# A change to a kernel

A Trainium2 kernel in raw Bass. Each change is traced through the code before it is run; then its result is given, and at the end why.

## The inputs

From the reference program:

~~~python
D_MODEL = 1024
BATCH = 1
SEQ = 512
DEPTH = 1
DEC_BATCH = 8
DEC_SEQ = 1
PAST_LEN = 2048
PAGE_SIZE = 128
H_A = 4
DK_A = 128
DV_A = 128
W_QK_A = H_A * DK_A
W_V_A = H_A * DV_A
C_CONV = 2 * W_QK_A + W_V_A
CONV_W = 4
CHUNK = 64
H_B = 8
HD_B = 64
W_B = H_B * HD_B
MOBA_BLOCK = 256
MOBA_TOPK = 3
Q_BLOCK = 64
ROPE_THETA = 500000.0
ROT_DIM = HD_B // 4
D_FF = 4 * D_MODEL
EPS = 1e-6
SPLIT_SIZES = (C_CONV, W_V_A, H_A, H_A, W_B, W_B, W_B, D_MODEL, D_MODEL)
N_IN = C_CONV + W_V_A + 2 * H_A + 3 * W_B + 2 * D_MODEL
F32 = jnp.float32
kernel_name = 'hybrid_gated_delta_moba_step'
_drawn_inputs = setup_inputs
def setup_inputs(seed: int = 0) -> dict:
    key = jax.random.key(seed)
    keys = jax.random.split(key, 20)
    n_pages = PAST_LEN // PAGE_SIZE
    n_pool = (DEC_BATCH * n_pages * 5) // 4
    def normal(k, shape, scale):
        return jax.random.normal(k, shape, F32) * scale
    def gain(k, shape):
        return 1.0 + normal(k, shape, 0.02)
    perm = jax.random.permutation(keys[4], n_pool)
    page_table = perm[:DEC_BATCH * n_pages].reshape(DEC_BATCH, n_pages).astype(jnp.int32)
    dt = jnp.exp(jax.random.uniform(keys[9], (DEPTH, H_A), F32, math.log(1e-3), math.log(1e-1)))
    return {
        'x_prompt': normal(keys[0], (BATCH, SEQ, D_MODEL), 1.0),
        'x_sample': normal(keys[1], (DEC_BATCH, DEC_SEQ, D_MODEL), 1.0),
        'cache_k': normal(keys[2], (DEPTH, n_pool, PAGE_SIZE, H_B, HD_B), 1.0),
        'cache_v': normal(keys[3], (DEPTH, n_pool, PAGE_SIZE, H_B, HD_B), 1.0),
        'page_table': page_table,
        'state_delta': normal(keys[5], (DEPTH, DEC_BATCH, H_A, DK_A, DV_A), 0.05),
        'state_conv': normal(keys[6], (DEPTH, DEC_BATCH, CONV_W - 1, C_CONV), 1.0),
        'norm1_w': gain(keys[7], (DEPTH, D_MODEL)),
        'w_in': normal(keys[8], (DEPTH, D_MODEL, N_IN), D_MODEL ** -0.5),
        'conv_w': normal(keys[10], (DEPTH, CONV_W, C_CONV), CONV_W ** -0.5),
        'a_log': jnp.log(jax.random.uniform(keys[11], (DEPTH, H_A), F32, 1.0, 16.0)),
        'dt_bias': dt + jnp.log(-jnp.expm1(-dt)),
        'delta_norm_w': gain(keys[12], (DEPTH, DV_A)),
        'w_proj_a': normal(keys[13], (DEPTH, W_V_A, D_MODEL), W_V_A ** -0.5),
        'w_proj_b': normal(keys[14], (DEPTH, W_B, D_MODEL), W_B ** -0.5),
        'w_out': normal(keys[15], (DEPTH, D_MODEL, D_MODEL), D_MODEL ** -0.5),
        'norm2_w': gain(keys[16], (DEPTH, D_MODEL)),
        'w_up': normal(keys[17], (DEPTH, D_MODEL, D_FF), D_MODEL ** -0.5),
        'w_down': normal(keys[18], (DEPTH, D_FF, D_MODEL), D_FF ** -0.5),
        'norm_f_w': gain(keys[19], (D_MODEL,)),
    }
def setup_inputs(seed=0):
    import zlib
    import numpy as np
    out = dict(_drawn_inputs(seed))
    spreads = {}
    factors = {'delta_norm_w': 65.478,
     'norm2_w': 9.353,
     'norm_f_w': 23.397,
     'cache_k': 4.447,
     'cache_v': 4.073}
    for name, (base, spread) in spreads.items():
        noise = np.random.default_rng([zlib.crc32(name.encode()), seed]).standard_normal(out[name].shape)
        drawn = base * np.exp(spread * noise) if base else spread * noise
        out[name] = jnp.asarray(drawn.astype(out[name].dtype))
    for name, factor in factors.items():
        out[name] = (out[name] * factor).astype(out[name].dtype)
    return out
~~~

## The kernel

This version passes the check below. Parts that the changes do not touch are left out, as marked.

~~~python
from contextlib import ExitStack
import numpy as np
import concourse.bass as bass
from concourse import mybir
ALU = mybir.AluOpType
ACT = mybir.ActivationFunctionType
AX = mybir.AxisListType
F32 = mybir.dt.float32
F32R = mybir.dt.float32r
I32 = mybir.dt.int32
U8 = mybir.dt.uint8
P = 128
DM = 1024
SEQ = 512
NS = 8
NT = SEQ + NS
KT = DM // P
# ... lines 18 to 20 left out
HA, DA = 4, 128
# ... lines 22 to 32 left out
CHUNK = 128
NCH = SEQ // CHUNK
# ... lines 35 to 59 left out
def delta_order():
    slots = [[(stage, c) for c in range(p, NCH, 2) for stage in STAGES] for p in range(2)]
    n = len(slots[0])
    order = []
    for i in range(n + LAG):
        if i < n:
            order.append(slots[0][i])
        if i >= LAG:
            order.append(slots[1][i - LAG])
    return order
GROUPS = NS * NPAGE // 2
ROUNDS = GROUPS // 2
U_C, U_Z, U_TURN = 13, 25, 7
# ... lines 73 to 94 stand in the diff
        fill[5 + half].append(("sm_kv", half))
        fill[6 + half].append(("sm_rows", half))
    for k in range(3):
# ... lines 98 to 104 stand in the diff
            if r == 15:
                fill[at + 2].append(("turn_values", 0))
    return fill
# ... lines 108 to 138 left out
def hybrid_step(nc, const_f, const_m, x_prompt, x_sample, cache_k, cache_v, page_table, state_delta, state_conv,
# ... lines 140 to 147 left out
    with ExitStack() as ctx:
        pos = [16512]
        def at(name, shape, dt=F32, offset=None):
# ... lines 151 to 176 left out
        ss = at("ss", [P, 8])
# ... lines 178 to 180 left out
        nbeta = at("nbeta", [P, 5, HA])
        gg = at("gg", [P, 5, HA])
        gt = at("gt", [P, 5, HA])
        gc = at("gc", [P, NCH, HA])
        egc = at("egc", [P, NCH, HA])
        glx = at("glx", [P, NCH, 2 * HA])
        ckb = at("ckb", [P, NCH, HA])
# ... lines 188 to 214 left out
        eps = at("eps", [P, 1])
# ... lines 216 to 259 left out
        An = at("An", [P, 2, HA, P], F32, d0 + 12288)
# ... lines 261 to 277 left out
        ps = ctx.enter_context(nc.psum_tensor("ps", [P, 8 * 512], F32))
        def bank(b, n=512, rows=P):
# ... lines 280 to 294 left out
        a_own, v_own, g_own = sem("a_own"), sem("v_own"), sem("g_own")
        w_split_hi, w_split_lo, unit_done = sem("w_split_hi"), sem("w_split_lo"), sem("unit_done")
        unit_out = sem("unit_out")
        names = """x_squares eps_set x_roots y_ready y_turned ht_turned ht_out xn_ready xh_out xl_out mq_turned mt_out mts_out vn_out rope_k
            k_prod k_red tap_out conv_out th_out silu_out tm_turned tm_out qk_turned qk_out att_sums att_max att_exp pt_turned
            pt_out att_pv onb_h_out onb_l_out sel_turned pv_done sq_out sq_red gb_sums
            dec_in dec_n dec_t gl_in gl_out q_scaled qg_scaled k_scaled k_ready q_turned qt_out qg_turned
            qgt_out ktr_turned kt_out kk_sums an_ready qk_sums qkt_ready eye_in d_ready e_turned e_out lv_q0 lv_q1 lv_q_out0 lv_q_out1
            lv_e0 lv_e1 lv_e_out0 lv_e_out1 lv_d0 lv_d1 lv_d_out0 lv_d_out1 wt_sums wt_out vn_sums vn_new o_sums s_sums s_out osq_out on_ms on_root
            on_ready on_turned on_gated ona_h_out ona_l_out bd_out sd_out gate_out mix_ready
            mh_out ml_out h_out sq2_out ssum_ready hx_h hx_l rel_out relsq_out uu_ready uh_out ul_out yt_turned
            hw_out yf_sums yf_root yf_inv ys_out ys_done y_act y_dve v_scaled vb_masked vb_turned att_norm att_turned""".split()
        S = {n: sem(n) for n in names}
        once = {
            "vector": """fw_out scr_out masks_out rope_q ba_out sp_in gate_ready gc_out own_out z_out0 z_out1
                z_out2 sm_ms ssr_in z_out3 sm_kq sm_bc sm_dlt sm_oms sel_red bias_ready lg_biased row_sums den_out
                sm_on sm_onl os_ready os_l inv_ready""".split(),
            "scalar": """sig_out sp_out egc_out sm_eg sm_tanh sm_sq ssr_out sm_rows0 sm_rows1 sm_osq tail_out0 tail_out1 tail_out2
                lg_exp own_exp sm_oroot sm_oh os_h""".split(),
# ... lines 314 to 324 left out
        def done(name):
            engine, i = once_at[name]
            return once_sem[engine], i + 1
# ... lines 328 to 348 left out
        def split_high(act, u, base=0):
# ... lines 350 to 353 left out
            act.activation(w_high[:, u % 2], w_raw[:, s], ACT.Copy).then_inc(S_hi, 1)
        def split_low(dve, u, base=0):
            dve.wait_ge(S_hi, base + (u + 1))
            dve.tensor_tensor(w_low[:, u % 2], w_raw[:, u % 4], w_high[:, u % 2].bitcast(F32),
                              ALU.subtract).then_inc(S_lo, 1)
# ... lines 359 to 391 left out
        def _(sp):
# ... lines 393 to 454 left out
            for g in range(groups, GROUPS):
                key_group(g)
                if g == groups + 1:
                    sp.wait_ge(S["pt_turned"], NA)
                    sp.wait_ge(S["att_pv"], NA)
                    sp.wait_ge(S["att_turned"], 4)
# ... lines 461 to 518 left out
        def _(g):
# ... lines 520 to 547 left out
            def new_row_taps():
                g.wait_ge(unit_out, U_C + NC12)
# ... lines 550 to 552 left out
                for i in range(CW - 1):
# ... lines 554 to 557 left out
                    else:
                        ins.then_inc(S["bd_out"], 1)
            def new_row_silu():
                g.wait_ge(*done("sm_tanh"))
                link(g.tensor_tensor(xp4[:, :, :, 0], xp4[:, :, :, 0], cvs[:], ALU.mult))
                g.tensor_tensor(cvs[:], cvs[:], xp4[:, :, :, 0], ALU.add).then_inc(S["bd_out"], 1)
            def new_row_factors():
                g.wait_ge(*done("sm_eg"))
                g.wait_ge(*done("gate_ready"))
                eye3 = bc(cf[0:NS, K_ID:K_ID + NS].rearrange("r (b o) -> r b o", o=1), [NS, NS, HA])
                g.tensor_tensor(bd64[:, 0:32].rearrange("r (b h) -> r b h", b=NS),
                                bc(eg8[:].rearrange("r (o h) -> r o h", o=1), [NS, NS, HA]), eye3, ALU.mult)\
# ... lines 570 to 575 stand in the diff
                if c >= 2:
                    g.wait_ge(S["o_sums"], c - 1)
                g.tensor_tensor(qkt[:, p], An[:, p], bc(cf[:, K_TRI:K_TRI + P].rearrange("p (o t) -> p o t", o=1), [P, HA, P]),
                                ALU.mult).then_inc(S["dec_t"], 1)
# ... lines 580 to 586 stand in the diff
                    behind[taken + keys_in_step(n)] = U_C + 2 + n // 2
                taken += keys_in_step(n)
# ... lines 589 to 600 stand in the diff
                    if b * 8 + r == 41:
# ... lines 602 to 607 stand in the diff
                        g.wait_ge(S_lo, behind[b * 8 + r])
                    g.wait_ge(kv_landed[r % 4], b * 64 + 32 * (r // 4 + 1))
# ... lines 610 to 615 left out
            for stage, c in delta_order():
                if stage == "decays" and c >= 2:
                    upper_decays(c)
                if stage == "turn":
# ... lines 620 to 624 left out
                    g.wait_ge(S["q_turned"], c + 1)
                    g.wait_ge(S["qg_scaled"], c + 1)
                    g.wait_ge(S["k_scaled"], c + 1)
# ... lines 628 to 633 stand in the diff
                        g.wait_ge(S["q_scaled"], c + 2)
                        g.tensor_tensor(q, q, wide(qks[:, c + 2, 0:HA]), ALU.mult).then_inc(S["q_scaled"], 1)
                        g.wait_ge(S["k_scaled"], c + 2)
                        g.tensor_tensor(k, k, wide(qks[:, c + 2, HA:]), ALU.mult).then_inc(S["k_scaled"], 1)
# ... lines 638 to 652 left out
        def _(act):
# ... lines 654 to 661 left out
            A(s1[:, 0:1], eps[:], ACT.Sqrt)
            for i, t in enumerate(TILES):
                n = P if t < 4 else NS
                act.wait_ge(x_landed[t], 16)
                A(junk[0:n, :], xin[0:n, t, :], ACT.Square, scale=DM ** -0.5, accum_out=ss[0:n, t:t + 1])\
                    .then_inc(S["x_squares"], 1)
                act.wait_ge(S["x_squares"], i + 1)
                A(rstd[0:n, t:t + 1], ss[0:n, t:t + 1], ACT.Sqrt, bias=eps[0:n]).then_inc(S["x_roots"], 1)
            act.wait_ge(S["xn_ready"], 1)
            A(xh[:, :, SEQ:NT], xn[:, 0, 0:KT * NS].rearrange("p (k b) -> p k b", k=KT), ACT.Copy)\
# ... lines 672 to 680 left out
            def kept_raw(i):
# ... lines 682 to 684 left out
                A(ht[:, 4 * part:4 * part + 4, t * P:t * P + n],
                  bank(7).rearrange("p (k c) -> p k c", k=4)[:, :, 0:n], ACT.Copy).then_inc(S["ht_out"], 1)
            def turned_out(m):
# ... lines 688 to 692 left out
                A(dst, src, ACT.Copy).then_inc(S["mt_out"], 1)
                A(mts[:, m * P:(m + 1) * P], bank(6, P, NS), ACT.Copy).then_inc(S["mts_out"], 1)
# ... lines 695 to 704 left out
            for u, (kind, j, _) in enumerate(UNITS1[:U_C]):
# ... lines 706 to 716 left out
                if kind in "qkv":
# ... lines 718 to 720 left out
                    A(mq[:, m % 2], mix_ps(u), ACT.Copy).then_inc(unit_out, 1)
                    if kind == "v":
                        act.wait_ge(unit_out, u + 1)
                        A(vnew_s[:, j], mq[:, m % 2, SEQ:NT], ACT.Copy).then_inc(S["vn_out"], 1)
                        act.wait_ge(S["vn_out"], j + 1)
                else:
                    A(baf[:], unit_ps(u % 2)[0:8, :], ACT.Copy).then_inc(unit_out, 1)
# ... lines 728 to 730 left out
                if u == 7:
                    act.wait_ge(*done("ba_out"))
                    A(beta[:], ba[:, :, 0:HA], ACT.Tanh, scale=0.5).then_inc(*did("sig_out"))
# ... lines 734 to 736 left out
                    A(gt[:], gt[:], ACT.Ln, bias=1.0).then_inc(*did("sp_out"))
                if U_TURN <= u:
                    head_out(u - U_TURN + u // 12)
                if u == 12:
                    split_high(act, 14)
                    act.wait_ge(*done("gc_out"))
                    A(egc[:], gc[:], ACT.Exp).then_inc(*did("egc_out"))
            def conv_taps(m):
                act.wait_ge(unit_done, U_C + m + 1)
# ... lines 746 to 749 left out
                A(tail[:, m], woven_ps(m)[:, SEQ - 3:NT], ACT.Copy).then_inc(unit_out, 1)
            def conv_tanh(m):
                act.wait_ge(S["conv_out"], m + 1)
                act.wait_ge(unit_out, U_C + m + 1)
                A(woven_ps(m)[:, 0:SEQ], cvr[:, m % 2], ACT.Tanh).then_inc(S["th_out"], 1)
            def z_tanh(m):
                act.wait_ge(unit_done, U_C + m + 1)
                A(zs[:, m - NC12], woven_ps(m), ACT.Tanh, scale=0.5).then_inc(unit_out, 1)
            def turned_probs(n):
# ... lines 759 to 762 left out
                A(probt[:, n % 2, 0:M], bank(6, M), ACT.Copy).then_inc(S["pt_out"], 1)
# ... lines 764 to 772 left out
            def attention_high(c):
                act.wait_ge(S["att_turned"], c + 1)
                if c == 0:
                    act.wait_ge(stored_kv, 64)
                A(onb_h[:, :, c * P:(c + 1) * P], turn_bank.rearrange("p (t c) -> p t c", t=4),
                  ACT.Copy).then_inc(S["onb_h_out"], 1)
# ... lines 779 to 781 left out
            for n in range(NA):
# ... lines 783 to 794 left out
                if n % 2:
                    if 1 <= m <= NC12:
                        conv_turned_out(m - 1)
                    split_high(act, U_C + m + 2)
# ... lines 799 to 804 left out
                if n == 24:
                    A(eg8[:], gg[0:NS, 4, :], ACT.Exp).then_inc(*did("sm_eg"))
                if n == 26:
                    act.wait_ge(S["bd_out"], 1)
                    A(xp4[:, :, :, 0], cvs[:], ACT.Tanh).then_inc(*did("sm_tanh"))
                if n == 28:
                    act.wait_ge(S["bd_out"], 2)
# ... lines 812 to 825 left out
                        .then_inc(stored_kv, 16)
                if h == TURN_AT and q_t >= 1:
                    attention_high(q_t - 1)
# ... lines 829 to 839 stand in the diff
                    load_unit(act, u + 4)
                act.wait_ge(unit_done, u + 1)
                if n == 3:
                    act.wait_ge(*done("sm_kv1"))
# ... lines 844 to 849 stand in the diff
            for i, (stage, c) in enumerate(delta_order()):
                p, rep = c % 2, c // 2
                lv = int(stage[-1]) if stage[-1].isdigit() else 0
                n_lv = (LEVELS - 1) * rep + lv
                X, Y = (by_head(b) for b in slot_banks(p))
                if stage == "decays":
                    act.wait_ge(S["gb_sums"], c + 1)
                    if c >= 2:
                        act.wait_ge(S["ona_l_out"], c - 1)
                    A(glx[:, c, 0:HA], X[:, :, P - 1], ACT.Copy).then_inc(S["dec_in"], 1)
                    for h in range(HA):
                        last = A(An[:, p, h], X[:, h], ACT.Abs, scale=-1.0, bias=gc[:, c, h:h + 1])
                    last.then_inc(S["dec_in"], 1)
                    act.wait_ge(S["dec_in"], 2 * c + 2)
                    A(An[:, p], An[:, p], ACT.Exp, scale=-1.0).then_inc(S["dec_n"], 1)
                    act.wait_ge(S["gl_in"], c + 1)
                    A(glx[:, c], glx[:, c], ACT.Exp).then_inc(S["gl_out"], 1)
                elif stage == "turn":
                    act.wait_ge(S["q_turned"], c + 1)
                    A(Dm[:, p], X, ACT.Copy).then_inc(S["qt_out"], 1)
                    act.wait_ge(S["ktr_turned"], c + 1)
                    A(Em[:, p], Y, ACT.Copy).then_inc(S["kt_out"], 1)
                elif stage == "products":
                    act.wait_ge(S["qk_sums"], c + 1)
                    A(Dm[:, p], bc(ident.rearrange("p (o t) -> p o t", o=1), [P, HA, P]), ACT.Copy).then_inc(S["eye_in"], 1)
                elif stage == "start":
                    act.wait_ge(S["e_turned"], c + 1)
                    A(Em[:, p], Y, ACT.Copy).then_inc(S["e_out"], 1)
                    act.wait_ge(S["qg_turned"], c + 1)
                    A(qgt[:, p], X, ACT.Copy).then_inc(S["qgt_out"], 1)
                elif stage.startswith("left"):
                    if lv > 1:
                        act.wait_ge(S[f"lv_d{p}"], (LEVELS - 2) * rep + lv - 1)
                        if lv < LEVELS - 1:
                            A(Dm[:, p], Y, ACT.Copy).then_inc(S[f"lv_d_out{p}"], 1)
                        else:
                            A(Dm[0:64, p, :, 0:64], Y[0:64, :, 0:64], ACT.Copy).then_inc(S[f"lv_d_out{p}"], 1)
                    act.wait_ge(S[f"lv_q{p}"], n_lv)
                    if lv < LEVELS - 1:
                        A(sq_[p][:], X, ACT.Copy).then_inc(S[f"lv_q_out{p}"], 1)
                    else:
                        A(sq_[p][0:64, :, 64:P], X[0:64, :, 64:P], ACT.Copy).then_inc(S[f"lv_q_out{p}"], 1)
                elif stage == "inverse_k":
                    act.wait_ge(S["wt_sums"], c + 1)
                    A(Dm[:, p], X, ACT.Copy).then_inc(S["wt_out"], 1)
                elif stage == "new_v":
                    act.wait_ge(S["vn_sums"], c + 1)
                    A(An[:, p], Y, ACT.Copy).then_inc(S["vn_new"], 1)
# ... lines 898 to 903 left out
                elif stage == "keep_out":
# ... lines 905 to 907 left out
                    A(ona_h[:, :, c * P:(c + 1) * P], An[:, p], ACT.Copy).then_inc(S["ona_h_out"], 1)
                for what, k in filled[i]:
                    if what == "gate" and k % 4 == 3:
                        gate(k // 4)
                    elif what == "sm_rows":
                        act.wait_ge(*done(f"sm_kv{k}"))
                        act.wait_ge(S["k_prod"], 40)
                        A(srow[:, k], bank(6 + k, 512, S_ROWS), ACT.Copy).then_inc(*did(f"sm_rows{k}"))
# ... lines 916 to 918 left out
                    elif what == "sm_oroot":
                        act.wait_ge(*done("sm_oms"))
                        A(sn[:], sn[:], ACT.Sqrt).then_inc(*did("sm_oroot"))
                    elif what == "sm_oh":
                        act.wait_ge(*done("sm_on"))
                        A(ona_h[:, :, SEQ:NT], sn[:].rearrange("p (h b) -> p h b", h=HA), ACT.Copy).then_inc(*did("sm_oh"))
                    elif what == "lg_exp":
                        act.wait_ge(*done("lg_biased"))
                        A(lg[:], lg[:], ACT.Exp, scale=ATT_SCALE).then_inc(*did("lg_exp"))
                        A(own[:], own[:], ACT.Exp, scale=ATT_SCALE).then_inc(*did("own_exp"))
                    elif what == "tail_out":
                        act.wait_ge(*done(f"tail_turned{k}"))
                        act.wait_ge(S["k_prod"], 24)
                        A(cst[:, 512 * k:512 * k + 512], bank(6, 512, 3 + NS), ACT.Copy).then_inc(*did(f"tail_out{k}"))
# ... lines 933 to 936 left out
            act.wait_ge(S["s_out"], NCH)
            act.dma_start(sd_prompt[0, 0].rearrange("h d e -> d h e"), st[:, NCH % 2]).then_inc(stored, 16)
            act.wait_ge(S["ona_l_out"], NCH)
# ... lines 940 to 942 left out
            A(onb_h[:, :, SEQ:NT], s4[:, 0:32].rearrange("p (c b) -> p c b", c=4), ACT.Copy).then_inc(*did("os_h"))
            gate(15)
            for j in range(8):
                split_high(act, U_MERGE + j + 2)
                act.wait_ge(S["mix_ready"], j + 1)
                A(mh[:, j], mx_[:], ACT.Copy, scale=0.5).then_inc(S["mh_out"], 1)
            for j in range(8):
# ... lines 950 to 954 left out
                A(xh[:, j], ht[:, j], ACT.Copy, scale=fw[:, R_N2 + j:R_N2 + j + 1]).then_inc(S["hx_h"], 1)
            def mlp(g, last=False):
                for i in range(16):
                    if 1 <= i <= 8:
                        act.wait_ge(S["uu_ready"], g * 8 + i)
                        A(mh[:, i - 1], uu[:, (i - 1) % 2], ACT.Copy).then_inc(S["uh_out"], 1)
# ... lines 961 to 967 left out
                    if last and i >= 8:
# ... lines 969 to 973 left out
                        A(hw[:, j], ht[:, j], ACT.Copy, scale=fw[:, R_NF + j:R_NF + j + 1]).then_inc(S["hw_out"], 1)
# ... lines 975 to 981 left out
            A(ys[:], ps[0:NS, 2048:2048 + DM], ACT.Copy).then_inc(S["ys_out"], 1)
            act.wait_ge(S["yf_sums"], 1)
            A(rstd[:, 0:4], ps[:, 0:4], ACT.Sqrt, bias=eps[:], scale=1.0 / DM).then_inc(S["yf_root"], 1)
            A(rstd[0:NS, 4:5], ps[0:NS, 4:5], ACT.Sqrt, bias=eps[0:NS], scale=1.0 / DM).then_inc(S["yf_root"], 1)
# ... lines 986 to 992 left out
        def _(v):
# ... lines 994 to 1061 left out
            def conv(m):
                v.wait_ge(S["tap_out"], m + 1)
                v.wait_ge(unit_out, U_C + m + 1)
# ... lines 1065 to 1077 left out
            def z_silu(m):
                v.wait_ge(unit_out, U_C + m + 1)
# ... lines 1080 to 1082 left out
            for u, (kind, j, _) in enumerate(UNITS1[:U_C]):
# ... lines 1084 to 1097 left out
                if u == 10:
                    v.wait_ge(*done("gc_sums"))
                    v.tensor_copy(gc[:].rearrange("p c h -> p (c h)"), bank(7, NCH * HA)).then_inc(*did("gc_out"))
# ... lines 1101 to 1104 left out
                if u == 8:
# ... lines 1106 to 1112 left out
                    TS(nbeta[:], beta[:], -1.0, None, ALU.mult).then_inc(*did("gate_ready"))
# ... lines 1114 to 1116 left out
            def attention_low(c):
                v.wait_ge(S["onb_h_out"], c + 1)
                TT(onb_l[:, :, c * P:(c + 1) * P], turn_bank.rearrange("p (t c) -> p t c", t=4),
                   onb_h[:, :, c * P:(c + 1) * P].bitcast(F32), ALU.subtract).then_inc(S["onb_l_out"], 1)
            def normalise_rows(q_t):
                v.wait_ge(S["att_exp"], HB * (q_t + 1))
                if q_t:
                    v.wait_ge(S["att_norm"], q_t)
                link(v.reciprocal(rrs[:], rs[:, HB * q_t:HB * (q_t + 1)]))
                if q_t:
                    v.wait_ge(S["att_turned"], q_t)
                v.wait_ge(S["att_pv"], HB * (q_t + 1))
                TT(att_n[:].rearrange("p (h d) -> p h d", h=HB), rows_bank.rearrange("p (h d) -> p h d", h=HB),
                   bc(rrs[:].rearrange("p (h o) -> p h o", o=1), [P, HB, DB]), ALU.mult).then_inc(S["att_norm"], 1)
            def maxima(n):
# ... lines 1132 to 1136 left out
                v.tensor_reduce(nbias[:, n % 3:n % 3 + 1], score_bank(n, N), AX.X, ALU.max, negate=True)\
# ... lines 1138 to 1141 left out
            for n in range(NA):
# ... lines 1143 to 1148 left out
                if n % 2 == 0 and n:
                    split_low(v, U_C + m + 2)
                if n == 0:
                    v.wait_ge(S["rope_k"], 4)
                    v.tensor_reduce(own[:], otmp[:].rearrange("b (h d) -> b h d", d=DB), AX.X, ALU.add)\
# ... lines 1154 to 1164 left out
                if n >= 25 and n % 2:
                    c = (n - 25) // 2
                    v.wait_ge(S["sq_out"], c + 1)
                    v.tensor_reduce(qks[:, c], sqc[:], AX.X, ALU.add).then_inc(S["sq_red"], 1)
                if h == NORM_AT and q_t >= 1:
                    normalise_rows(q_t - 1)
                if h == TURN_AT and q_t >= 1:
                    attention_low(q_t - 1)
            v.wait_ge(*done("sm_sums"))
            TS(sn2[:], bank(4, 64), EPS, None, ALU.add).then_inc(*did("sm_ms"))
            v.wait_ge(S["sq_red"], NCH)
# ... lines 1176 to 1190 stand in the diff
                link(TT(cvs[:, 0:8].rearrange("p t b -> p (t b)"), cvs[:, 0:8].rearrange("p t b -> p (t b)"), sn2[:], ALU.mult))
                link(TS(cvs[:, 0:4], cvs[:, 0:4], Q_SCALE, None, ALU.mult))
                link(v.tensor_copy(kq[:, :, 0].rearrange("p (b h) -> p b h", h=HA), cvs[:, 4:8].rearrange(by_token)))
# ... lines 1194 to 1198 left out
            def new_outputs():
# ... lines 1200 to 1206 left out
                link(TT(d, d, cvs[:, 8:12].rearrange(by_token), ALU.subtract))
# ... lines 1208 to 1210 left out
                link(TT(by_token4(so[:]), o, by_token4(sn[:]), ALU.subtract))
                TS(by_token4(dl[:]), d, -1.0, None, ALU.mult).then_inc(*did("sm_dlt"))
            def new_means():
                v.wait_ge(*done("sm_osum"))
                TS(sn[:], bank(7, 32), 1.0 / DA, EPS, ALU.mult, ALU.add).then_inc(*did("sm_oms"))
            def new_gated():
                v.wait_ge(*done("sm_oroot"))
                link(v.reciprocal(sn[:], sn[:]))
                link(TT(so[:], so[:], sn[:], ALU.mult))
                STT(sn[:].rearrange("p (h b) -> p h b", h=HA), so[:].rearrange("p (b h) -> p h b", h=HA),
                    fw[:, R_DN:R_DN + 1], zs[:, :, SEQ:NT], ALU.mult, ALU.mult).then_inc(*did("sm_on"))
            def new_low():
                v.wait_ge(*done("sm_oh"))
                TT(ona_l[:, :, SEQ:NT], sn[:].rearrange("p (h b) -> p h b", h=HA), ona_h[:, :, SEQ:NT].bitcast(F32),
                   ALU.subtract).then_inc(*did("sm_onl"))
            def reduce_pages():
                for half in range(2):
# ... lines 1228 to 1231 left out
                    if half:
                        ins.then_inc(*did("sel_red"))
# ... lines 1234 to 1268 left out
            def sum_rows():
                v.wait_ge(*done("lg_exp"))
                link(v.tensor_reduce(s1[:], lg[:].rearrange("p b h g -> p (b h) g"), AX.X, ALU.add))
                v.wait_ge(*done("own_exp"))
                TT(s2[0:NS, :].rearrange("r (b h) -> r b h", b=NS),
                   bc(own[:].rearrange("r (o h) -> r o h", o=1), [NS, NS, HB]),
                   bc(cf[0:NS, K_ID:K_ID + NS].rearrange("r (b o) -> r b o", o=1), [NS, NS, HB]), ALU.mult).then_inc(*did("row_sums"))
            def denominators():
                v.wait_ge(*done("den_sums"))
                link(v.tensor_copy(s3[:], bank(7, 128)[:, 64:128]))
                v.reciprocal(s4[:], bank(7, 64)).then_inc(*did("den_out"))
# ... lines 1280 to 1301 left out
            for i, (stage, c) in enumerate(delta_order()):
# ... lines 1303 to 1306 left out
                X, Y = (head4(x) for x in slot_banks(p))
                if stage == "sums":
                    if c < 2:
# ... lines 1310 to 1317 stand in the diff
                    v.wait_ge(S["kt_out"], c + 1)
                    v.wait_ge(S["kk_sums"], c + 1)
                    v.wait_ge(S["dec_t"], c + 1)
                    for h in range(HA):
                        ins = STT(An[:, p, h], Y[:, h], nbeta[:, c, h:h + 1], An[:, p, h],
# ... lines 1323 to 1325 left out
                    TT(qkt[:, p], X, qkt[:, p], ALU.mult).then_inc(S["qkt_ready"], 1)
                    v.wait_ge(S["eye_in"], c + 1)
                    v.wait_ge(S["an_ready"], c + 1)
                    v.copy_predicated(Dm[:, p], rows(cm[:, 0, 0]), An[:, p]).then_inc(S["d_ready"], 1)
# ... lines 1330 to 1338 left out
                elif stage == "new_state":
                    v.wait_ge(S["s_sums"], c + 1)
                    if c == 0:
                        v.tensor_copy(st[:, 1], X).then_inc(S["s_out"], 1)
                    else:
                        v.wait_ge(S["s_out"], c)
                        v.wait_ge(S["gl_out"], c + 1)
                        v.wait_ge(S["o_sums"], c)
                        for h in range(HA):
                            ins = STT(st[:, (c + 1) % 2, h], st[:, c % 2, h], glx[:, c, h:h + 1],
                                      X[:, h], ALU.mult, ALU.add)
                        ins.then_inc(S["s_out"], 1)
                elif stage == "normalise":
                    v.wait_ge(S["osq_out"], c + 1)
                    link(v.tensor_reduce(on_st[:, p], sq_[p][:], AX.X, ALU.add))
# ... lines 1354 to 1358 left out
                elif stage == "keep_out":
# ... lines 1360 to 1365 left out
                    TT(ona_l[:, :, c * P:(c + 1) * P], An[:, p], ona_h[:, :, c * P:(c + 1) * P].bitcast(F32),
                       ALU.subtract).then_inc(S["ona_l_out"], 1)
# ... lines 1368 to 1418 left out
            TT(onb_l[:, :, SEQ:NT], s4[:, 0:32].rearrange("p (c b) -> p c b", c=4), onb_h[:, :, SEQ:NT].bitcast(F32),
               ALU.subtract).then_inc(*did("os_l"))
# ... lines 1421 to 1491 left out
        def _(pe):
# ... lines 1493 to 1609 left out
            def gate(n, first=0, last=KT):
                u = U_GATE + n
                if first == 0:
                    pe.wait_ge(S_lo, u + 1)
                    if n < 2:
                        pe.wait_ge(*done(f"z_out{2 + n}"))
                    else:
                        pe.wait_ge(S["gate_out"], n if n < GATES_DELTA else n - 1)
                end = product(pe, u, gate_ps(n), xh[:, first:last], xl[:, first:last], range(first, last),
                              whole=KT, first=first)
                if last == KT:
                    end.then_inc(unit_done, 1)
# ... lines 1622 to 1654 left out
            def turn_rows_out(q_t):
                pe.wait_ge(S["att_norm"], q_t + 1)
                pe.wait_ge(S["pt_out"], min(NA, HB * (q_t + 1) + TURN_AT + 1))
                turn4(6, [att_n[:, t * P:(t + 1) * P] for t in range(4)]).then_inc(S["att_turned"], 1)
# ... lines 1659 to 1669 left out
            for n in range(NA):
# ... lines 1671 to 1684 left out
                if n % 2 and 3 <= n <= 2 * NC12 + 1:
                    turn_conv((n - 3) // 2)
                if n % HB == TURN_AT and n >= HB:
# ... lines 1688 to 1697 stand in the diff
                    last = tr(bank(6, rows=3 + NS)[:, t * P:(t + 1) * P], tail[:, 4 * k + t, :], ident)
                last.then_inc(*did(f"tail_turned{k}"))
            def spread_factors():
                pe.wait_ge(S["att_norm"], 4)
                pe.wait_ge(S["bd_out"], 4)
# ... lines 1703 to 1728 left out
            def turn_scores():
                pe.wait_ge(S["k_red"], GROUPS)
                pe.wait_ge(S["onb_l_out"], 4)
                pe.wait_ge(*done("sm_oms"))
# ... lines 1733 to 1738 left out
            def turn_pages():
                pe.wait_ge(*done("sel_red"))
# ... lines 1741 to 1749 left out
            def sum_weights():
                pe.wait_ge(*done("row_sums"))
# ... lines 1752 to 1755 left out
            def turn_values(q):
                pe.wait_ge(S["vb_masked"], masked(4 * q + 3) + 1)
                if q == 0:
                    pe.wait_ge(*done("den_out"))
# ... lines 1760 to 1763 left out
            def value_round(n):
                b, part = divmod(n, 4)
                if n == 0:
                    pe.wait_ge(*done("lg_exp"))
                elif part == 0:
                    pe.wait_ge(S["vb_masked"], masked(b - 1))
                for g in (2 * n, 2 * n + 1):
                    pe.wait_ge(kv_landed[g % 4], 32 * (2 * NS + g // 4 + 1))
                    for i in range(2):
                        strip = 2 * (g % 2) + i
                        last = mm(bank(6)[32 * strip:32 * strip + 32, :],
                                  lg[:, b].rearrange("p h (s r) -> p r (h s)", r=4)[:, part],
                                  ring[:, g % 4, i, :], start=(part == 0), stop=(part == 3), skip_group_check=True)
                    last.then_inc(S["pv_done"], 1)
# ... lines 1778 to 1797 left out
            for i, (stage, c) in enumerate(delta_order()):
# ... lines 1799 to 1801 left out
                X, Y = slot_banks(p)
                def part(i):
                    return [tm[:, c, i * 512 + h * P:i * 512 + (h + 1) * P] for h in range(HA)]
                if stage == "sums":
# ... lines 1806 to 1808 left out
                        pe.wait_ge(*done("ssr_in"))
                        pe.wait_ge(S["gate_out"], 1)
                    heads(X, [(lambda h: bc(gg[:, c, h:h + 1], [P, P]), lambda h: cf[:, K_TRI:K_TRI + P])])\
                        .then_inc(S["gb_sums"], 1)
                elif stage == "turn":
                    pe.wait_ge(S["q_scaled"], c + 1)
                    pe.wait_ge(S["gl_in"], c + 1)
                    pe.wait_ge(S["dec_in"], 2 * c + 2)
                    turn_heads(X, part(0)).then_inc(S["q_turned"], 1)
                    pe.wait_ge(S["k_scaled"], c + 1)
                    if c >= 2:
                        pe.wait_ge(S["on_gated"], c - 1)
                    turn_heads(Y, part(1)).then_inc(S["ktr_turned"], 1)
                elif stage == "products":
                    pe.wait_ge(S["kt_out"], c + 1)
                    heads(Y, [(lambda h: Em[:, p, h], lambda h: Em[:, p, h])]).then_inc(S["kk_sums"], 1)
                    heads(X, [(lambda h: Em[:, p, h], lambda h: Dm[:, p, h])]).then_inc(S["qk_sums"], 1)
                elif stage == "start":
                    pe.wait_ge(S["d_ready"], c + 1)
                    turn_heads(Y, [Dm[:, p, h] for h in range(HA)]).then_inc(S["e_turned"], 1)
                    pe.wait_ge(S["qg_scaled"], c + 1)
                    pe.wait_ge(S["qkt_ready"], c + 1)
                    turn_heads(X, [sq_[p][:, h] for h in range(HA)]).then_inc(S["qg_turned"], 1)
                elif stage.startswith("left"):
# ... lines 1833 to 1841 left out
                    if lv < LEVELS - 1:
                        diagonal_blocks(lv, X, An[:, p], Em[:, p]).then_inc(S[f"lv_q{p}"], 1)
                    else:
                        for h in range(HA):
                            last = mm(X[0:64, h * P + 64:(h + 1) * P], An[64:P, p, h, 0:64], Em[64:P, p, h, 64:P],
# ... lines 1847 to 1859 left out
                elif stage == "inverse_k":
                    pe.wait_ge(S[f"lv_e_out{p}"], (LEVELS - 1) * (rep + 1))
                    pe.wait_ge(S["k_ready"], c + 1)
# ... lines 1863 to 1872 left out
                elif stage == "new_state":
                    pe.wait_ge(S["vn_new"], c + 1)
                    heads(X, [(lambda h: tm[:, c, h * P:(h + 1) * P], lambda h: An[:, p, h])]).then_inc(S["s_sums"], 1)
                    from_state = [(lambda h: qgt[:, p, h], lambda h: st[:, c % 2, h])] if c else []
                    heads(Y, from_state + [(lambda h: qkt[:, p, h], lambda h: An[:, p, h])])\
# ... lines 1878 to 1881 left out
                for what, k in filled[i]:
                    if what == "gate":
                        gate(k // 4, 2 * (k % 4), 2 * (k % 4) + 2)
# ... lines 1885 to 1892 left out
                    elif what == "sel_turn":
                        turn_scores()
                    elif what == "sel2_turn":
                        turn_pages()
                    elif what == "bias":
                        spread_bias()
                    elif what == "den":
                        sum_weights()
                    elif what == "tail":
                        turn_tail(k)
                    elif what == "round":
# ... lines 1904 to 1910 stand in the diff
            gate(10)
            value_round(27)
            gate(11)
            value_round(28)
            gate(12)
            value_round(29)
            gate(13)
            value_round(30)
            gate(14)
            value_round(31)
            gate(15, 0, 4)
            turn_values(1)
            gate(15, 4, 8)
# ... lines 1924 to 1989 left out
def kernel(**inputs):
# ... lines 1991 to 1996 left out
    for name, a in named:
        a = np.ascontiguousarray(a)
        arrays[f"in_{name}"] = a
        args.append(nc.dram_tensor(f"in_{name}", a.shape, mybir.dt.from_np(a.dtype), kind="ExternalInput").ap())
    for i, shape in enumerate(_OUTS):
        args.append(nc.dram_tensor(f"out_{i}", shape, F32, kind="ExternalOutput").ap())
# ... lines 2003 to 2005 left out
~~~

## The check

Each version is built for the chip and then run in the instruction-level simulator with its race detector on. The run must end, and the outputs must be finite and agree with the reference within bounds. A version can fail by a data race, a semaphore race, a deadlock, NaN or inf, wrong values, a read of memory that it has not written, or a refusal by the build. The simulator fills memory that was never written with NaN and refuses most reads of bytes that still belong to an earlier tile.

## Change 1, to the kernel above

~~~diff
--- before.py
+++ after.py
@@ -73,22 +73,24 @@
 S_ROWS = 98
 NC12, NWOVEN = U_Z - U_C, N1 - U_C
 def keys_in_unit(u):
-    return 2 if 7 <= u < 12 else 0
+    return 2 if 5 <= u < 12 else 0
 def keys_in_step(n):
+    if n < 8 and n % 2:
+        return n // 5 % 2 if n < 7 else 0
     return 2 if n % 8 == 5 or n >= 24 and n % 2 else 1
 KEYS_BEFORE = sum(keys_in_unit(u) for u in range(U_C)) + sum(keys_in_step(n) for n in range(NA))
-ROUNDS_DELTA = 25
+ROUNDS_DELTA = 26
 GATES_DELTA = 9
 def delta_fill():
     fill = [[] for _ in range(len(delta_order()))]
     for i in range(GROUPS - KEYS_BEFORE):
-        fill[i + (i >= 2)].append(("key", i))
-    quarters = [0, 1, 1, 2, 2, 3, 3, 6, 8, 9, 10, 11, 13, 15, 18, 19, 20, 21, 22, 23, 36, 43, 44, 45, 46, 47, 48, 82, 83, 88, 89]
+        fill[i - (i >= 3)].append(("key", i))
+    quarters = [0, 1, 1, 2, 2, 3, 3, 6, 8, 9, 10, 11, 13, 14, 16, 17, 18, 19, 20, 21, 36, 43, 44, 45, 46, 47, 48, 82, 83, 88, 89]
     for i, at in enumerate(quarters):
         fill[at].append(("gate", 5 + i))
     for name, at in (("sm_prep", 2), ("sm_bcast", 4), ("sm_bc", 4), ("sm_turn", 8), ("sm_delta", 9), ("sm_osq", 10), ("sm_osum", 12),
-                     ("sm_oms", 13), ("sel_turn", 17), ("sel_red", 18), ("sel2_turn", 19), ("select", 20), ("bias", 22),
-                     ("lg_bias", 23), ("lg_exp", 23), ("row_sums", 24), ("den", 25), ("den_out", 26), ("sm_oroot", 36), ("sm_on", 37),
+                     ("sm_oms", 13), ("sel_turn", 15), ("sel_red", 16), ("sel2_turn", 17), ("select", 18), ("bias", 20),
+                     ("lg_bias", 21), ("lg_exp", 21), ("row_sums", 22), ("den", 23), ("den_out", 24), ("sm_oroot", 36), ("sm_on", 37),
                      ("sm_oh", 40), ("sm_onl", 41)):
         fill[at].append((name, 0))
     for half in range(2):
@@ -98,7 +100,7 @@
         fill[11 + k].append(("tail", k))
         fill[12 + k].append(("tail_out", k))
     for r in range(ROUNDS_DELTA):
-        at = 26 + 13 * r // 5
+        at = 24 + 13 * r // 5
         fill[at].append(("round", r))
         if r % 4 == 3:
             fill[at + 1].append(("mask", r // 4))
@@ -570,6 +572,9 @@
                     .then_inc(S["bd_out"], 1)
                 g.tensor_tensor(bd64[:, 32:64].rearrange("r (b h) -> r b h", b=NS),
                                 bc(beta[0:NS, 4:5, :], [NS, NS, HA]), eye3, ALU.mult).then_inc(S["bd_out"], 1)
+            def key_factors():
+                g.wait_ge(*done("egc_out"))
+                g.tensor_tensor(ckb[:], nbeta[:, 0:NCH], egc[:], ALU.mult).then_inc(S["bd_out"], 1)
             def upper_decays(c):
                 p = c % 2
                 g.wait_ge(S["dec_n"], c + 1)
@@ -580,7 +585,7 @@
             behind = {}
             taken = 0
             for u in range(U_C):
-                behind[taken + 1] = u + 3
+                behind[taken + 1] = u + (4 if u == U_C - 2 else 3)
                 taken += keys_in_unit(u)
             for n in range(NA):
                 if n and n % 2 == 0:
@@ -589,12 +594,13 @@
             behind[KEYS_BEFORE] = U_GATE + 2
             for b in range(NS):
                 for r in range(8):
-                    if b * 8 + r == 0:
+                    if b * 8 + r == 4:
                         g.wait_ge(S["rope_k"], 1)
-                    if b * 8 + r == 6:
+                    if b * 8 + r == 10:
                         rotate_keys()
                     if b * 8 + r == 8:
                         g.wait_ge(qb_rest, 16)
+                    if b * 8 + r == 12:
                         rotate_new_key()
                     if b * 8 + r == 38:
                         new_row_taps()
@@ -602,6 +608,7 @@
                         new_row_silu()
                     if b * 8 + r == 43:
                         new_row_factors()
+                        key_factors()
                     if b * 8 + r in (KEYS_BEFORE + 4, KEYS_BEFORE + 9):
                         upper_decays((b * 8 + r - KEYS_BEFORE) // 9)
                     if b * 8 + r in behind:
@@ -628,6 +635,7 @@
                     g.wait_ge(S["gl_out"], c + 1)
                     link(g.tensor_tensor(q, k, wide(glx[:, c, HA:]), ALU.mult))
                     g.wait_ge(S["ktr_turned"], c + 1)
+                    g.wait_ge(S["bd_out"], 5)
                     g.tensor_tensor(k, k, wide(ckb[:, c]), ALU.mult).then_inc(S["k_ready"], 1)
                     if c < 2:
                         q, k = (by_head(tm[:, c + 2, i * 512:(i + 1) * 512]) for i in range(2))
@@ -829,11 +837,10 @@
             act.wait_ge(*done("ssr_in"))
             A(qks[:], qks[:], ACT.Sqrt)
             A(sn2[:], sn2[:], ACT.Sqrt).then_inc(*did("ssr_out"))
-            attention_high(3)
+            A(ss[:, 0:1], eps[:], ACT.Tanh)
             act.wait_ge(S["pt_turned"], NA)
             act.wait_ge(S["att_pv"], NA)
             act.wait_ge(S["tm_turned"], NC12)
-            act.wait_ge(S["att_turned"], 4)
             def gate(n):
                 u = U_GATE + n
                 if n < 12:
@@ -844,6 +851,7 @@
                 A((gate_a if n < 8 else gate_b)[:, n % 8], gate_ps(n), ACT.Tanh, scale=0.5).then_inc(S["gate_out"], 1)
                 split_high(act, u + 2)
             gate(0)
+            attention_high(3)
             def by_head(ap):
                 return ap.rearrange("p (h c) -> p h c", h=HA)
             filled = delta_fill()
@@ -1176,15 +1184,13 @@
             TS(qks[:], qks[:], EPS, None, ALU.add).then_inc(*did("ssr_in"))
             z_silu(NWOVEN - 1)
             reduce_keys(n_red, 1)
-            normalise_rows(3)
             split_low(v, U_GATE + 1)
-            attention_low(3)
             v.wait_ge(*done("ssr_out"))
             link(v.reciprocal(qks[:], qks[:]))
             link(TS(qks[:, :, 0:HA], qks[:, :, 0:HA], Q_SCALE, None, ALU.mult))
-            v.wait_ge(*done("egc_out"))
-            link(TT(ckb[:], nbeta[:, 0:NCH], egc[:], ALU.mult))
+            normalise_rows(3)
             reduce_keys(n_red + 1, 1)
+            attention_low(3)
             by_token = "p h b -> p b h"
             def new_rows():
                 link(v.reciprocal(sn2[:], sn2[:]))
@@ -1310,8 +1316,8 @@
                         TT(q, q, wide(qks[:, c, 0:HA]), ALU.mult).then_inc(S["q_scaled"], 1)
                         TT(k, k, wide(qks[:, c, HA:]), ALU.mult).then_inc(S["k_scaled"], 1)
                 elif stage == "decays":
-                    v.wait_ge(S["dec_in"], 2 * c + 1)
-                    TT(glx[:, c, HA:], glx[:, c, 0:HA], gc[:, c], ALU.subtract).then_inc(S["gl_in"], 1)
+                    v.wait_ge(S["gb_sums"], c + 1)
+                    TT(glx[:, c, HA:], X[:, :, P - 1], gc[:, c], ALU.subtract).then_inc(S["gl_in"], 1)
                     v.wait_ge(S["q_scaled"], c + 1)
                     TT(sq_[p][:], q, wide(egc[:, c]), ALU.mult).then_inc(S["qg_scaled"], 1)
                 elif stage == "products":
@@ -1688,10 +1694,9 @@
                     turn_rows_out(n // HB - 1)
             gate(0, 0, 2)
             pv_prompt(NA - 1)
-            gate(0, 2, 6)
+            gate(0, 2, 8)
+            gate(1, 0, 2)
             turn_rows_out(3)
-            gate(0, 6, 8)
-            gate(1, 0, 2)
             def turn_tail(k):
                 pe.wait_ge(*done(f"tail_out{k - 1}" if k else "sm_dlt"))
                 for t in range(4):
@@ -1904,7 +1909,6 @@
                         value_round(k)
                     elif what == "turn_values":
                         turn_values(k)
-            value_round(25)
             pe.wait_ge(S["on_gated"], NCH)
             gate(9)
             value_round(26)
~~~

### Trace

1. The hunks, in order.
- `keys_in_unit`/`keys_in_step`: key groups shift earlier. `ROUNDS_DELTA` goes 25 to 26, and `delta_fill` positions move.
- `at = 24 + 13 * r // 5`: value rounds start two stages earlier.
- Pool `key_factors`: new write of `ckb`, a fifth `bd_out`.
- `behind`: key 13's bound becomes `u + 4`.
- Pool `rope_k` wait goes from group 0 to 4, `rotate_keys` from 6 to 10, `rotate_new_key` from 8 to 12.
- Pool waits `bd_out` 5 before reading `ckb`.
- ScalarE: a Tanh into `ss[:, 0:1]`; `attention_high(3)` moves behind `gate(0)`; the early `att_turned` wait goes.
- VectorE: `normalise_rows(3)`/`attention_low(3)` move later; the `egc_out` wait and the `ckb` product go.
- VectorE decays: waits `gb_sums` and reads PSUM `X` instead of `glx`.
- PE: `gate(0, 2, 8)` and `gate(1, 0, 2)` move before `turn_rows_out(3)`; `value_round(25)` moves into the fill.

2. Key counts. Units 5..11 give 14 (before: 10). Steps 0..7 give 1,0,1,0,1,1,1,0 = 5 (before: 9). If NA is 32 (HB 8 over four query tiles), steps 8..31 give 30 both ways. `KEYS_BEFORE` stays 49, and with 64 groups 15 remain. `i - (i >= 3)` places them at 0,1,2,2,3,...,13, ahead of `sel_turn` at 15, which waits `k_red` for `GROUPS`. The totals agree.

3. Can key 13 wait for a split that is itself behind its reduction? The bounds are key 1: S_lo 8, key 3: 9, key 11: 13, key 13: 15, key 15: 15. ScalarE issues `split_high(act, 14)` at `u == 12`. The DVE lines placing the low split and the unit reductions are left out. Two reductions remain after the attention loop (`n_red`, `n_red + 1`) and 15 in the fill, so 47 precede them: the reductions trail by two keys, which fits one step of lag. Key 13 would then be reduced after unit 12, where unit 14 is split. That order is not printed, so no fault is shown.

4. The rotations: group 8 still waits `qb_rest`, and `rotate_new_key` comes at group 12, whose predecessors need only S_lo 13. DVE's `rope_k` 4 wait at n = 0 can still be met. What `rope_k` 1 protects for groups 0..3 is left out.

5. `ckb` on Pool. `new_row_factors` waits `gate_ready`, which covers `nbeta`; `key_factors` waits `egc_out`, incremented at unit 12. Operands are all SBUF, legal for Pool. `bd_out` counts 1 (taps), 2 (silu), 3 and 4 (factors), 5 (keys). PE's wait for 4 cannot be met early by the fifth, which is issued last on that FIFO. The reader's `g.wait_ge(S["bd_out"], 5)` orders write before read even on the same engine.

6. DVE lost `v.wait_ge(*done("egc_out"))`, yet decays still reads `egc[:, c]`. Is that read bare? `done` returns one per-engine semaphore with an ordinal. `ssr_out` belongs to the scalar list after `egc_out`, so `v.wait_ge(*done("ssr_out"))` covers it too. Closed there.

7. Possible cycle at the attention tail. PE: `gate(0)`, `pv_prompt(31)`, the rest of gate 0, the first quarter of gate 1, `turn_rows_out(3)`. Gate 1 needs `z_out3` and S_lo `U_GATE + 2`; DVE supplies both in `z_silu(NWOVEN - 1)` and `split_low(v, U_GATE + 1)`, before `normalise_rows(3)`. ScalarE gives `ssr_out` early, finishes gate 0, then waits `att_turned` 4, for which PE needs only `att_norm` 4. DVE reaches that after `ssr_out`, then waits `onb_h_out` 4. No cycle is visible.

8. Does gate 1 overwrite the rows still to be normalised? Its wait for `z_out3` ties its PSUM to the last woven unit, which was live beside `rows_bank` during attention. `turn_rows_out(3)` still holds PE behind `att_norm` 4 before delta sums. The new Tanh writes `ss[:, 0:1]`, whose printed reader, the `rstd` square root, is earlier on ScalarE; `eps` is already initialised.

9. Rounds: r = 0 at 24, r = 12 at 55, r = 25 at 89. The gate quarters already use index 89, so it exists. Round 0 waits `lg_exp` (placed at 21), den stands at 23. Gate quarters number 31, k = 5..35, following five done beforehand; both sequences stay whole.

10. The decays stage. For c = 0 PE fills `X`, four heads of 128 fp32 columns, one whole 2 KiB bank, and increments `gb_sums` to 1. ScalarE then reads it: `A(glx[:, c, 0:HA], X[:, :, P - 1], ACT.Copy)`, then four `ACT.Abs` over `X[:, h]`. DVE now does `v.wait_ge(S["gb_sums"], c + 1)` and `TT(glx[:, c, HA:], X[:, :, P - 1], gc[:, c], ALU.subtract)`. Both engines wait for the same increment. The old text waited `dec_in` 2c + 1 and read `glx` from SBUF, so DVE stayed out of the bank.

11. Does anything else order the two? ScalarE's wait on `gl_in` c + 1 comes only before the second Exp, after all five reads. DVE waits neither `dec_in` nor `dec_n` before its read. For c >= 2 `ona_l_out` c - 1 orders an older chunk only. PE's turn waits `gl_in` and `dec_in` 2c + 2, so overwriting `X` is safe, but the two readers stay unordered at c = 0..3. Data values are right: the subtraction sees the same column the copy saw, and it has only one PSUM input.

12. Is read beside read harmless? The Trainium skill's page "PSUM — Partial Sum Buffer" says two engines on one bank and quadrant at once raise PSUM_COLLISION, ScalarE read with VectorE read included, and that colliding readers get wrong data. The kernel elsewhere keeps such readers apart: `conv(m)` on DVE waits `unit_out` `U_C + m + 1`, ScalarE's tail copy out of `woven_ps(m)`, besides `tap_out`. Here the same partitions and bank are read with no edge between them.

13. Forecast. The certain finding is the unordered ScalarE and DVE reads of bank `X` in decays, first met at c = 0: a PSUM bank conflict, the data-race class. Possible hangs in step 3 rest on unseen lines and rank below. The remaining doubt is whether the detector counts two reads of a bank.

Verdict before the run: it fails with a data race (chance of passing: 36 in 100).

### Result

The version failed with a data race.

~~~text
PsumBankConflict: PSUM bank conflict (core 0): Activation READ(ps) and the earlier DVE READ(ps) both use PSUM bank 2, partitions 0-31, and nothing orders them: the earlier instruction is DVE instruction #282 and engine Activation is only synchronized with DVE instructions through #275.
Prior Instruction I-5003 : DVE TensorTensor wait:S[gb_sums]>=1 out=[dt.float32@glx_77_set+4:[[32, 128], [1, 4]]] in=[dt.float32@ps_set+1151:[[4096, 128], [128, 4]], dt.float32@gc_75_set:[[16, 128], [1, 4]]] op=AluOpType.subtract  update:S[gl_in]++1
Current Instruction I-3625 : ACT Activation wait:S[gb_sums]>=1 out=[dt.float32@glx_77_set:[[32, 128], [1, 4]]] in=[dt.float32@ps_set+1151:[[4096, 128], [128, 4]], 0, 1, 0] func=ActivationFunctionType.Copy  update:S[dec_in]++1
~~~

## Trying a fix

Steps 10 and 11 found this. I-5003 on DVE and I-3625 on Activation both wait `gb_sums` >= 1 and read bank 2 for chunk 0. Waiting `dec_in` 2c + 1 and reading `glx` supplies the missing order and keeps DVE out of the bank.

~~~diff
--- before.py
+++ after.py
@@ -1317,6 +1317,6 @@
                         TT(k, k, wide(qks[:, c, HA:]), ALU.mult).then_inc(S["k_scaled"], 1)
                 elif stage == "decays":
-                    v.wait_ge(S["gb_sums"], c + 1)
-                    TT(glx[:, c, HA:], X[:, :, P - 1], gc[:, c], ALU.subtract).then_inc(S["gl_in"], 1)
+                    v.wait_ge(S["dec_in"], 2 * c + 1)
+                    TT(glx[:, c, HA:], glx[:, c, 0:HA], gc[:, c], ALU.subtract).then_inc(S["gl_in"], 1)
                     v.wait_ge(S["q_scaled"], c + 1)
                     TT(sq_[p][:], q, wide(egc[:, c]), ALU.mult).then_inc(S["qg_scaled"], 1)
~~~

DVE now starts after the ScalarE copy of the column and reads SBUF, so the pair of reads in one bank is gone for all four chunks. ScalarE makes that first `dec_in` increment before it waits for `gl_in`, so no cycle arises. The count 2c + 1 is that of the passing version. What remains is a second fault in the moved key groups, attention tail or value rounds, partly behind left-out lines. Chance of passing: 77 in 100.

The patched version passed the check.

The patched version passed; it was not run on a chip. The patch cures the fault: DVE leaves the bank and waits for the ScalarE copy. The message names bank 2 for chunk 0 only. The bank behind `X` comes from `slot_banks(p)`, whose lines are left out, so bank 2 is not shown for the odd chunks. The two reads in one bank are removed for every chunk all the same. It gives up the part of the change that released the DVE subtraction at `gb_sums`. Moving ScalarE's `gl_in` wait ahead of its copy, so that the copy and the four `ACT.Abs` reads of `X` all follow the DVE read, would likely keep that read; this was not run. The moved key groups, attention tail and rounds passed only together, so no hunk is proven alone.

## Why change 1 failed

The deciding rule is the message's and that of the Trainium skill's page "PSUM — Partial Sum Buffer": two engines on one bank and quadrant need an order, reads included. Before the change, the `dec_in` wait and the read of `glx` in SBUF kept DVE out of the bank in this stage. That page gives a collision error and wrong data for a ScalarE read beside a VectorE read, so a chip would be harmed where the reads overlap; not run.

The trace in hindsight. Steps 10 to 12 decided it and hold: both engines released by one increment, no edge between their reads, and reads against reads count.

Recounted: 14 + 5 + 30 = 49 key groups before, 15 left; key 13's bound is 15; round 25 lands at 89; 31 gate quarters.

Step 7 is wrong that PE needs only `att_norm` 4 for `att_turned` 4: `turn_rows_out(3)` also waits for `pt_out`, up to `NA`. The run that passed shows that this wait is met.

The first result settles step 13's doubt whether two reads of a bank count. The patched version ran to the end, all four chunks included, so the hangs asked about in steps 3 and 7 did not occur, and no second fault showed. Steps 3, 4 and 8 leaned partly on left-out lines; the pass bears them out for the whole version, not line by line.

To carry over. When a change moves an operand from an SBUF copy to its PSUM source, check which other engines read or write that bank and what orders each of them against the moved read. A shared semaphore increment that releases both is no order between them; any two engines on one bank and quadrant, two reads included, need an ordering edge.
